# A change to a kernel

A Trainium2 kernel in Tile for eight cores. Each change is traced through the code before it is run; then its result is given, and at the end why.

## The inputs

From the reference program:

~~~python
D_MODEL = 1024
BATCH = 1
SEQ = 512
DEPTH = 1
CHUNK = 64
D_MIX = D_MODEL
D_A = D_MIX // 2
D_B = D_MIX - D_A
H_A = 8
DH_A = D_A // H_A
H_B = 8
DH_B = D_B // H_B
SGU_BLOCK = 128
Q_BLOCK = 128
D_FF = 2816
N_SUB = 3
OFF_Z_A = 0
OFF_Q = 2 * D_A
OFF_K = OFF_Q + D_B
OFF_V = OFF_K + D_B
OFF_F = OFF_V + D_B
N_IN = OFF_F + H_B
EPS = 1e-6
NEG_INF = -1e30
kernel_name = 'hybrid_sgu_fox_macaron_block'
_first_inputs = setup_float32
_narrow_inputs = setup_float32
_drawn_inputs = setup_float32
def setup_float32(seed: int = 0) -> dict:
    key = jax.random.key(0)
    ks = jax.random.split(key, 20)
    f32 = jnp.float32
    n = lambda k, shape, s: jax.random.normal(k, shape, f32) * s
    return {
        'x': n(ks[0], (BATCH, SEQ, D_MODEL), 1.0),
        'c': n(ks[1], (BATCH, D_MODEL), 1.0),
        'w_ada': n(ks[2], (DEPTH, D_MODEL, N_SUB * 3 * D_MODEL), 0.1 * D_MODEL ** -0.5),
        'b_ada': n(ks[3], (DEPTH, N_SUB * 3 * D_MODEL), 0.01),
        'norm_pre_g': 1.0 + n(ks[4], (DEPTH, N_SUB, D_MODEL), 0.02),
        'norm_post_g': 1.0 + n(ks[5], (DEPTH, N_SUB, D_MODEL), 0.02),
        'ffn_w_gate': n(ks[6], (DEPTH, 2, D_MODEL, D_FF), D_MODEL ** -0.5),
        'ffn_w_up': n(ks[7], (DEPTH, 2, D_MODEL, D_FF), D_MODEL ** -0.5),
        'ffn_w_down': n(ks[8], (DEPTH, 2, D_FF, D_MODEL), D_FF ** -0.5),
        'w_in': n(ks[9], (DEPTH, D_MODEL, N_IN), D_MODEL ** -0.5),
        'sgu_ln_g': 1.0 + n(ks[10], (DEPTH, D_A), 0.02),
        'sgu_ln_b': n(ks[11], (DEPTH, D_A), 0.02),
        'sgu_w': n(ks[12], (DEPTH, H_A, SGU_BLOCK, SGU_BLOCK), SGU_BLOCK ** -0.5),
        'sgu_b': 1.0 + n(ks[13], (DEPTH, H_A, SGU_BLOCK), 0.02),
        'fox_b_f': 2.0 + n(ks[14], (DEPTH, H_B), 0.5),
        'gnorm_a_g': 1.0 + n(ks[15], (DEPTH, D_A), 0.02),
        'gnorm_b_g': 1.0 + n(ks[16], (DEPTH, D_B), 0.02),
        'w_out': n(ks[17], (DEPTH, D_MIX, D_MODEL), D_MIX ** -0.5),
    }
def setup_float32(seed=0):
    import zlib
    import numpy as np
    out = dict(_first_inputs(seed))
    spreads = {}
    factors = {'norm_post_g': 2.973,
     'sgu_ln_g': 8.0,
     'sgu_ln_b': 8.0,
     'sgu_b': 7.465,
     'gnorm_a_g': 5.815,
     'gnorm_b_g': 5.674}
    for name, (base, spread) in spreads.items():
        noise = np.random.default_rng([zlib.crc32(name.encode()), seed]).standard_normal(out[name].shape)
        drawn = base * np.exp(spread * noise) if base else spread * noise
        out[name] = __import__('jax').numpy.asarray(drawn.astype(out[name].dtype))
    for name, factor in factors.items():
        out[name] = (out[name] * factor).astype(out[name].dtype)
    return out
def setup_float32(seed=0):
    out = dict(_narrow_inputs(seed))
    wider = {'sgu_ln_g': 6.95, 'sgu_ln_b': 6.8, 'sgu_b': 6.5, 'gnorm_a_g': 4.9, 'gnorm_b_g': 4.91}
    for name, times in wider.items():
        mean = out[name].mean()
        out[name] = (mean + times * (out[name] - mean)).astype(out[name].dtype)
    return out
def setup_float32(seed=0):
    import zlib
    import numpy as np
    out = dict(_drawn_inputs(seed))
    spreads = {}
    factors = {}
    for name, (base, spread) in spreads.items():
        noise = np.random.default_rng([zlib.crc32(name.encode()), seed]).standard_normal(out[name].shape)
        drawn = base * np.exp(spread * noise) if base else spread * noise
        out[name] = __import__('jax').numpy.asarray(drawn.astype(out[name].dtype))
    for name, factor in factors.items():
        out[name] = (out[name] * factor).astype(out[name].dtype)
    return out
def setup_inputs():
    return {k: jnp.asarray(v).astype(jnp.bfloat16) for k, v in setup_float32(0).items()}
~~~

## The kernel

This version passes the check below.

~~~python
from concourse import mybir, dve_ops
import concourse.bass as bass
AF = mybir.ActivationFunctionType
OP = mybir.AluOpType
AX = mybir.AxisListType
BF = mybir.dt.bfloat16
F32 = mybir.dt.float32
ALL = ("core_a", "core_b", "hbm")
GRP = [list(range(8))]
EPS = 1e-6
NCH = 2
CT = 512 // NCH
OWN = CT // 8
NT = CT // 128
FW = OWN * 8
INFO = mybir.DependencyInfo(mybir.DependencyClass.Sync, mybir.DependencyReason.DATA)
def input_shard_spec():
    return {
        "c": (None, ALL),
        "w_ada": (None, ALL, None),
        "ffn_w_gate": (None, None, None, ALL),
        "ffn_w_up": (None, None, None, ALL),
        "ffn_w_down": (None, None, ALL, None),
        "sgu_ln_g": (None, ALL),
        "sgu_ln_b": (None, ALL),
        "sgu_w": (None, ALL, None, None),
        "sgu_b": (None, ALL, None),
        "fox_b_f": (None, ALL),
    }
def kernel(tc, ins, outs):
    nc = tc.nc
    PE, ACT, DVE, POOL, SP = nc.tensor, nc.scalar, nc.vector, nc.gpsimd, nc.sync
    out = outs[0]
    from contextlib import ExitStack
    with ExitStack() as es:
        cp = es.enter_context(tc.sbuf_pool(name="const", bufs=1))
        wp = es.enter_context(tc.sbuf_pool(name="work", bufs=2))
        w1 = es.enter_context(tc.sbuf_pool(name="work1", bufs=1))
        ps_gu = es.enter_context(tc.psum_pool(name="psgu", bufs=3))
        ps_dn = es.enter_context(tc.psum_pool(name="psdn", bufs=2))
        ps_y = es.enter_context(tc.psum_pool(name="psy", bufs=1))
        ps_st = es.enter_context(tc.psum_pool(name="psst", bufs=1))
        ps_m = es.enter_context(tc.psum_pool(name="psm", bufs=1))
        def after(load, ins):
            tc.add_manual_dep(load.ins, ins.ins.name, INFO, reason="load order")
        ACT.preload_act_table_set("natural_log_exp_and_others")
        cT = cp.tile([128, 1], BF, name="cT")
        wada = cp.tile([128, 9216], BF, name="wada")
        vecn = cp.tile([128, 128], BF, name="vecn")
        xn = [cp.tile([128, 1024], BF, name=f"xn{t}") for t in range(4)]
        wg = [cp.tile([128, 8, 352], BF, name=f"wg{s}") for s in range(2)]
        wu = [cp.tile([128, 8, 352], BF, name=f"wu{s}") for s in range(2)]
        wd = [cp.tile([128, 3, 1024], BF, name=f"wd{s}") for s in range(2)]
        xo = cp.tile([8 * 8, 1024], BF, name="xo")
        FT = [(0, 128), (128, 128), (256, 96)]
        def load_x(t, e):
            return e.dma_start(out=xn[t][:], in_=ins["x"][0, t * 128:(t + 1) * 128, :])
        def load_gu(w, key, s, k0, k1, e):
            return e.dma_start(out=w[s][:, k0:k1, :], in_=ins[key][0, s, k0 * 128:k1 * 128, :].rearrange("(k p) f -> p k f", p=128))
        def load_d(s, part, e):
            if part == 0:
                return e.dma_start(out=wd[s][:, 0:2, :], in_=ins["ffn_w_down"][0, s, 0:256, :].rearrange("(k p) d -> p k d", p=128))
            return e.dma_start(out=wd[s][0:96, 2, :], in_=ins["ffn_w_down"][0, s, 256:352, :])
        ACT.dma_start(out=cT[:], in_=ins["c"][0, :].rearrange("(p o) -> p o", o=1))
        load_x(0, SP)
        load_x(1, SP)
        SP.dma_start(out=wada[:, 0:2048], in_=ins["w_ada"][0, :, 0:2048])
        ACT.dma_start(out=vecn[0:72, :], in_=ins["b_ada"][0, :].rearrange("(r c) -> r c", c=128))
        ACT.dma_start(out=vecn[72:96, :], in_=ins["norm_pre_g"][0].rearrange("s (r c) -> (s r) c", c=128))
        load_gu(wg, "ffn_w_gate", 0, 0, 4, SP)
        ident = cp.tile([128, 128], BF, name="ident")
        ones = cp.tile([1, 128], BF, name="ones")
        c10 = cp.tile([128, 128], BF, name="c10")
        blk = cp.tile([128, 128], BF, name="blk")
        maskn = cp.tile([128, 128], BF, name="maskn")
        tri = cp.tile([128, 128], F32, name="tri")
        onesf = cp.tile([128, 128], F32, name="onesf")
        epsf = cp.tile([128, 1], F32, name="epsf")
        POOL.memset(ident[:], 0.0)
        POOL.affine_select(ident[:], ident[:], [[-1, 128]], OP.not_equal, 1.0, base=0, channel_multiplier=1)
        POOL.memset(maskn[:], 0.0)
        POOL.affine_select(maskn[:], maskn[:], [[-1, 128]], OP.is_ge, -1e30, base=0, channel_multiplier=1)
        DVE.memset(onesf[:], 1.0)
        POOL.affine_select(tri[:], onesf[:], [[1, 128]], OP.is_ge, 0.0, base=0, channel_multiplier=-1)
        DVE.memset(ones[:], 1.0)
        DVE.memset(epsf[:], EPS)
        DVE.memset(c10[:], 2.0 ** -10)
        DVE.memset(blk[:], 0.0)
        DVE.memset(blk[0:64, 0:64], 2.0 ** -9)
        DVE.memset(blk[64:128, 64:128], 2.0 ** -9)
        def rsqrt(v, n, tag, scale=1.0):
            l = wp.tile([128, n], F32, name=f"rl{tag}")
            r = wp.tile([128, n], F32, name=f"rr{tag}")
            ACT.activation(l[:], v, AF.Ln, scale=scale, bias=epsf[:, 0:1])
            ACT.activation(r[:], l[:], AF.Exp, scale=-0.5)
            return r
        def sigmoid(o, x, scale=1.0):
            ACT.activation(o, x, AF.Exp, scale=-scale)
            ACT.activation(o, o, AF.Ln, bias=1.0)
            ACT.activation(o, o, AF.Exp, scale=-1.0)
        vecT = cp.tile([128, 128], F32, name="vecT")
        mods = cp.tile([128, 72], F32, name="mods")
        Ssc = [cp.tile([128, 8], F32, name=f"S{s}") for s in range(3)]
        Gsc = [cp.tile([128, 8], F32, name=f"G{s}") for s in range(3)]
        scb = cp.tile([128, 1], BF, name="scb")
        def ada(b0, b1, tag):
            n = b1 - b0
            mp = ps_m.tile([128, n], F32, name="m")
            for b in range(b0, b1):
                PE.matmul(mp[:, b - b0:b - b0 + 1], wada[:, b * 128:(b + 1) * 128], scb[:], start=True, stop=True)
            mine = cp.tile([128, n], F32, name=f"adam{tag}")
            allm = cp.tile([128, 8, n], F32, name=f"adaa{tag}")
            DVE.tensor_copy(mine[:], mp[:])
            with tc.collective(replica_groups=GRP, shared_outs=[allm[:]], sems=1, stream="a") as cc:
                k = cc.remote_dma_broadcast_einops(allm[:], mine[:], remote_sem=cc.sems[0], repeat="R p f -> S p R f")
                cc.wait_inc(cc.sems[0], k, acquire=[allm[:]])
            yield cc
            DVE.tensor_reduce(mods[:, b0:b1], allm[:].rearrange("p r f -> p f r"), AX.X, OP.add)
            DVE.tensor_add(mods[:, b0:b1], mods[:, b0:b1], vecT[:, b0:b1])
            yield
        def mod_scale(s):
            c0 = (s * 3 + 1) * 8
            DVE.scalar_tensor_tensor(Ssc[s][:], mods[:, c0:c0 + 8], 1.0, vecT[:, 72 + 8 * s:80 + 8 * s], OP.add, OP.mult)
        def mod_gate(s):
            c0 = (s * 3 + 2) * 8
            DVE.scalar_tensor_tensor(Gsc[s][:], mods[:, c0:c0 + 8], 1.0, vecT[:, 96 + 8 * s:104 + 8 * s], OP.add, OP.mult)
        def shift(s):
            return mods[:, s * 24:s * 24 + 8]
        th_c = cp.tile([128, 1], F32, name="th_c")
        sigmoid(th_c[:], cT[:])
        DVE.tensor_mul(scb[:], th_c[:], cT[:])
        hT0 = [cp.tile([128, 8, CT], BF, name=f"hT0_{ch}") for ch in range(NCH)]
        def xstat(ch):
            ssq = wp.tile([128, NT], F32, name="ssq")
            j0 = w1.tile([128, 1024], BF, name="junk0")
            j1 = w1.tile([128, 1024], BF, name="junk1")
            a, b = xn[ch * NT], xn[ch * NT + 1]
            ACT.activation(j0[:], a[:], AF.Square, accum_out=ssq[:, 0:1])
            DVE.custom_op(dve_ops.TENSOR_TENSOR_REDUCE, out=j1[:], in0=b[:], in1=b[:], s0=0.0, s1=1.0, accum_out=ssq[:, 1:2])
            r = rsqrt(ssq[:], NT, "x", 1.0 / 1024)
            ACT.activation(a[:], a[:], AF.Copy, scale=r[:, 0:1])
            DVE.tensor_scalar(b[:], b[:], r[:, 1:2], None, OP.mult)
        def xtrans(ch):
            tps = []
            for d4 in range(0, 8, 4):
                tp = ps_dn.tile([128, 4, CT], BF, name="dn")
                for t in range(NT):
                    for dd in range(4):
                        PE.transpose(tp[:, dd, t * 128:(t + 1) * 128], xn[ch * NT + t][:, (d4 + dd) * 128:(d4 + dd + 1) * 128], ident[:])
                tps.append(tp)
            return tps
        def xmod(ch, tps):
            for dt in range(8):
                src = tps[dt // 4][:, dt % 4, :]
                if dt % 2 == 0:
                    DVE.tensor_scalar(hT0[ch][:, dt, :], src, Ssc[0][:, dt:dt + 1], mods[:, dt:dt + 1], OP.mult, OP.add)
                else:
                    ACT.activation(hT0[ch][:, dt, :], src, AF.Identity, scale=Ssc[0][:, dt:dt + 1], bias=mods[:, dt:dt + 1])
        xstat(0)
        ga = ada(0, 16, "a")
        cca = next(ga)
        tps = xtrans(0)
        vps = ps_st.tile([128, 128], BF, name="st")
        PE.transpose(vps[:, 0:96], vecn[0:96, :], ident[0:96, 0:96])
        DVE.tensor_copy(vecT[:, 0:96], vps[:, 0:96])
        for l in (load_gu(wg, "ffn_w_gate", 0, 4, 8, SP), load_gu(wu, "ffn_w_up", 0, 0, 4, SP),
                  load_gu(wu, "ffn_w_up", 0, 4, 8, SP), load_x(2, SP), load_x(3, SP), load_d(0, 0, SP), load_d(0, 1, SP)):
            after(l, cca.last_trigger) if False else None
        next(ga)
        mod_scale(0)
        xmod(0, tps)
        vecm = cp.tile([32, 128], BF, name="vecm")
        SP.dma_start(out=vecm[0:24, :], in_=ins["norm_post_g"][0].rearrange("s (r c) -> (s r) c", c=128))
        SP.dma_start(out=vecm[24:32, 0:64], in_=ins["gnorm_b_g"][0, :].rearrange("(r c) -> r c", c=64))
        SP.dma_start(out=vecm[24:32, 64:128], in_=ins["gnorm_a_g"][0, :].rearrange("(r c) -> r c", c=64))
        pid = SP.partition_id()
        for ch in range(NCH):
            SP.dma_start(out=xo[ch * OWN:(ch + 1) * OWN, :], in_=ins["x"][0, bass.ds(pid * OWN + ch * CT, OWN), :])
        SP.dma_start(out=wada[:, 2048:5632], in_=ins["w_ada"][0, :, 2048:5632])
        SP.dma_start(out=wada[:, 5632:9216], in_=ins["w_ada"][0, :, 5632:9216])
        win = cp.tile([128, 8, 321], BF, name="win")
        wsn = cp.tile([128, 128], BF, name="wsn")
        lng = cp.tile([128, 64], BF, name="lng")
        lnb = cp.tile([128, 64], BF, name="lnb")
        sgub = cp.tile([1, 128], BF, name="sgub")
        bfb = cp.tile([128, 1], BF, name="bfb")
        wout = cp.tile([128, 8, 1024], BF, name="wout")
        wsT = cp.tile([128, 128], BF, name="wsT")
        def loads_mix(dep):
            wsrc = ins["w_in"][0]
            ls = []
            ls.append(SP.dma_start(out=win[:, :, 320:321], in_=wsrc[:, bass.ds(pid + 2560, 1)].rearrange("(k p) f -> p k f", p=128)))
            for j, off in ((3, 512), (4, 2048), (0, 1024), (1, 0), (2, 1536)):
                ls.append(SP.dma_start(out=win[:, :, j * 64:(j + 1) * 64], in_=wsrc[:, bass.ds(pid * 64 + off, 64)].rearrange("(k p) f -> p k f", p=128)))
            ls.append(SP.dma_start(out=wsn[:], in_=ins["sgu_w"][0, 0]))
            ls.append(SP.dma_start(out=lng[:], in_=ins["sgu_ln_g"][0:1, :].to_broadcast([128, 64])))
            ls.append(SP.dma_start(out=lnb[:], in_=ins["sgu_ln_b"][0:1, :].to_broadcast([128, 64])))
            ls.append(SP.dma_start(out=sgub[:], in_=ins["sgu_b"][0]))
            ls.append(SP.dma_start(out=bfb[:], in_=ins["fox_b_f"][0:1, :].to_broadcast([128, 1])))
            after(ls[0], dep)
        def loads_out(half, dep):
            for q in range(half * 4, half * 4 + 4, 2):
                for p0, r0 in ((64, 0), (0, 512)):
                    l = SP.dma_start(out=wout[p0:p0 + 64, q:q + 2, :], in_=ins["w_out"][0, r0 + q * 64:r0 + (q + 2) * 64, :].rearrange("(r c) d -> c r d", c=64))
                    after(l, dep)
        def loads_ffn2(which, dep):
            if which == 0:
                ls = [load_gu(wg, "ffn_w_gate", 1, 0, 4, SP), load_gu(wg, "ffn_w_gate", 1, 4, 8, SP)]
            elif which == 1:
                ls = [load_gu(wu, "ffn_w_up", 1, 0, 4, SP), load_gu(wu, "ffn_w_up", 1, 4, 8, SP)]
            else:
                ls = [load_d(1, 0, SP), load_d(1, 1, SP)]
            for l in ls:
                after(l, dep)
        def ffn(s, ch, rhs, gate_first=False):
            actT = wp.tile([128, 3, CT], BF, name="actT")
            gus = {}
            def mm(ft, j):
                f0, fm = FT[ft]
                if ft not in gus:
                    gus[ft] = ps_gu.tile([128, 2, CT], F32, name="gu")
                w = (wg, wu)[j][s]
                for k in range(8):
                    m = PE.matmul(gus[ft][0:fm, j, :], w[:, k, f0:f0 + fm], rhs(k), start=k == 0, stop=k == 7)
                return m
            def act(ft):
                fm = FT[ft][1]
                gu = gus[ft]
                th = wp.tile([128, CT], F32, name="th")
                gt = wp.tile([128, CT], F32, name="gt")
                sigmoid(th[0:fm, :], gu[0:fm, 0, :])
                DVE.tensor_mul(gt[0:fm, :], th[0:fm, :], gu[0:fm, 0, :])
                DVE.tensor_mul(actT[0:fm, ft, :], gt[0:fm, :], gu[0:fm, 1, :])
            if gate_first:
                for ft in range(3):
                    mm(ft, 0)
                for ft in range(3):
                    m = mm(ft, 1)
                    act(ft)
                    yield m
            else:
                for ft in range(3):
                    mm(ft, 0)
                    yield None
                    m = mm(ft, 1)
                    act(ft)
                    yield m
            part = wp.tile([128, 8, 8, OWN], BF, name="part")
            recv = wp.tile([128, 8, FW], BF, name="recv")
            for dp in range(4):
                dn = ps_dn.tile([128, 2, CT], F32, name="dn")
                for j in range(2):
                    dt = dp * 2 + j
                    for ft, (f0, fm) in enumerate(FT):
                        m = PE.matmul(dn[:, j, :], wd[s][0:fm, ft, dt * 128:(dt + 1) * 128], actT[0:fm, ft, :], start=ft == 0, stop=ft == 2)
                o = part[:, :, dp * 2:dp * 2 + 2, :].rearrange("p s t c -> p t s c")
                i = dn[:].rearrange("p t (s c) -> p t s c", c=OWN)
                if dp % 2 == 0:
                    e = ACT.activation(o, i, AF.Copy)
                else:
                    e = DVE.tensor_copy(o, i)
                if dp < 3:
                    yield m
            with tc.collective(replica_groups=GRP, shared_outs=[recv[:]], sems=1, stream=ch) as cc:
                k = cc.remote_dma_broadcast_einops(recv[:], part[:].rearrange("p s t c -> p s (t c)"), remote_sem=cc.sems[0], rearrange="R p S f -> S p R f")
                cc.wait_inc(cc.sems[0], k, acquire=[recv[:]])
            recvs[(s, ch)] = recv
            yield e
        recvs = {}
        def bc_tok(v8):
            return v8.unsqueeze(2).to_broadcast([128, 8, OWN])
        def bc_dt(r):
            return r.unsqueeze(1).to_broadcast([128, 8, OWN])
        def colsum(sq, lhs):
            st = ps_st.tile([128, OWN], F32, name="st")
            for dt in range(8):
                PE.matmul(st[:], lhs[:], sq[:, dt, :], start=dt == 0, stop=dt == 7)
            return st
        def reduce_recv(s, ch):
            y = ps_y.tile([128, 8, OWN], F32, name="y")
            for r in range(8):
                PE.matmul(y[:].rearrange("p t c -> p (t c)"), ident[:], recvs[(s, ch)][:, r, :], start=r == 0, stop=r == 7)
            return y
        xcur = {}
        hgs = {}
        def exchange(s, ch, y, cmat, half):
            x = xcur[(s, ch)]
            sq = wp.tile([128, 8, OWN], BF, name="sq")
            yG = wp.tile([128, 8, OWN], F32, name="yG")
            ACT.activation(sq[:], y[:], AF.Square)
            DVE.scalar_tensor_tensor(yG[:], y[:], half, bc_tok(Gsc[s][:]), OP.mult, OP.mult)
            yield
            st = colsum(sq, cmat)
            yield
            r = rsqrt(st[:], OWN, "n")
            t = wp.tile([128, 8, OWN], F32, name="yt")
            DVE.tensor_mul(t[:], yG[:], bc_dt(r[:]))
            if s == 2:
                xb = wp.tile([128, 8, OWN], BF, name="xb")
                DVE.tensor_add(xb[:], t[:], x[:])
                yield
                op_ = ps_m.tile([OWN, 1024], BF, name="m")
                for dt in range(8):
                    PE.transpose(op_[:, dt * 128:(dt + 1) * 128], xb[:, dt, :], ident[:])
                ob = w1.tile([OWN, 1024], BF, name="ob")
                ACT.activation(ob[:, 0:512], op_[:, 0:512], AF.Copy)
                DVE.tensor_copy(ob[:, 512:1024], op_[:, 512:1024])
                og = w1.tile([OWN, 8, 1024], BF, name="og")
                with tc.collective(replica_groups=GRP, shared_outs=[og[:]], sems=1, stream=ch) as cc:
                    k = cc.remote_dma_broadcast_einops(og[:], ob[:], remote_sem=cc.sems[0], repeat="R p f -> S p R f")
                    cc.wait_inc(cc.sems[0], k, acquire=[og[:]])
                SP.dma_start(out=out[0, ch * CT:(ch + 1) * CT, :].rearrange("(r c) d -> c r d", c=OWN), in_=og[:])
                yield
                return
            xnew = wp.tile([128, 8, OWN], F32, name=f"xnew{s % 2}")
            DVE.tensor_add(xnew[:], t[:], x[:])
            xcur[(s + 1, ch)] = xnew
            sq2 = wp.tile([128, 8, OWN], BF, name="sq")
            xS = wp.tile([128, 8, OWN], F32, name="xS")
            ACT.activation(sq2[:], xnew[:], AF.Square)
            DVE.tensor_mul(xS[:], xnew[:], bc_tok(Ssc[s + 1][:]))
            yield
            st = colsum(sq2, c10)
            yield
            r = rsqrt(st[:], OWN, "n")
            t = wp.tile([128, 8, OWN], F32, name="yt")
            DVE.tensor_mul(t[:], xS[:], bc_dt(r[:]))
            h = wp.tile([128, 8, OWN], BF, name="h")
            last = DVE.tensor_add(h[:], t[:], bc_tok(shift(s + 1)))
            hg = wp.tile([128, 8, FW], BF, name=f"hg{s}")
            with tc.collective(replica_groups=GRP, shared_outs=[hg[:]], sems=1, stream=ch) as cc:
                if s == 0:
                    k = cc.remote_dma_broadcast_einops(hg[:], h[:], remote_sem=cc.sems[0], repeat="R p t c -> S p t (R c)")
                else:
                    k = cc.remote_dma_broadcast_einops(hg[:], h[:].rearrange("p t c -> p (t c)"), remote_sem=cc.sems[0], repeat="R p f -> S p R f")
                cc.wait_inc(cc.sems[0], k, acquire=[hg[:]])
            hgs[(s + 1, ch)] = hg[:] if s == 0 else hg[:].rearrange("p r (t c) -> p r t c", c=OWN)
            yield last
        kT = cp.tile([64, 512], BF, name="kT")
        vat = cp.tile([128, 4, 64], BF, name="vat")
        ncb = cp.tile([128, 512], F32, name="ncb")
        lf = cp.tile([128, 4], F32, name="lf")
        ys = {}
        def gelu(x, shape, p0, p1, tag):
            sq = wp.tile(shape, F32, name=f"gs{tag}")
            z = wp.tile(shape, F32, name=f"gz{tag}")
            g = wp.tile(shape, F32, name=f"gg{tag}")
            ACT.activation(sq[p0:p1], x, AF.Square)
            DVE.tensor_scalar(sq[p0:p1], sq[p0:p1], 0.044715, 1.0, OP.mult, OP.add)
            DVE.tensor_mul(z[p0:p1], sq[p0:p1], x)
            sigmoid(z[p0:p1], z[p0:p1], 2 * 0.7978845608028654)
            DVE.tensor_mul(g[p0:p1], z[p0:p1], x)
            return g
        def mixer(ch):
            hg = hgs[(1, ch)]
            tb = ch * CT
            T0 = ch * NT
            nat = ps_m.tile([128, NT, 129], F32, name="m")
            for t in range(NT):
                for k in range(8):
                    PE.matmul(nat[:, t, :], hg[:, k, t * 128:(t + 1) * 128], win[:, k, 192:321], start=k == 0, stop=k == 7)
            qu = ps_gu.tile([128, CT], F32, name="gu")
            for k in range(8):
                PE.matmul(qu[:], win[:, k, 0:128], hg[:, k, :], start=k == 0, stop=k == 7)
            kp = ps_gu.tile([64, CT], F32, name="gu")
            for k in range(8):
                PE.matmul(kp[:], win[:, k, 128:192], hg[:, k, :], start=k == 0, stop=k == 7)
            fx = wp.tile([128, NT], F32, name="fx")
            ax = wp.tile([128, NT], F32, name="ax")
            DVE.tensor_scalar(fx[:], nat[:, :, 128], bfb[:, 0:1], None, OP.add)
            DVE.scalar_tensor_tensor(ax[:], fx[:], -1.0, fx[:], OP.mult, OP.max)
            ACT.activation(ax[:], ax[:], AF.Exp, scale=-1.0)
            ACT.activation(ax[:], ax[:], AF.Ln, bias=1.0)
            DVE.scalar_tensor_tensor(lf[:, T0:T0 + NT], fx[:], 0.0, ax[:], OP.min, OP.subtract)
            gv = gelu(nat[:, :, 0:64], [128, NT, 64], 0, 128, "v")
            DVE.tensor_copy(vat[:, T0:T0 + NT, :], nat[:, :, 64:128])
            vst = wp.tile([128, 2, NT], F32, name="vst")
            vsq = w1.tile([128, NT, 64], F32, name="vsq")
            DVE.tensor_reduce(vst[:, 0, :], gv[:], AX.X, OP.add)
            DVE.tensor_mul(vsq[:], gv[:], gv[:])
            DVE.tensor_reduce(vst[:, 1, :], vsq[:], AX.X, OP.add)
            vall = wp.tile([128, 8, 2 * NT], F32, name="vall")
            with tc.collective(replica_groups=GRP, shared_outs=[vall[:]], sems=1, stream=ch) as cc:
                k = cc.remote_dma_broadcast_einops(vall[:], vst[:].rearrange("p a b -> p (a b)"), remote_sem=cc.sems[0], repeat="R p f -> S p R f")
                cc.wait_inc(cc.sems[0], k, acquire=[vall[:]])
            yield
            cb = ps_dn.tile([128, NT, 128], F32, name="dn")
            for t in range(NT):
                for tt in range(t + 1):
                    PE.matmul(cb[:, t, :], lf[:, T0 + tt:T0 + tt + 1].to_broadcast([128, 128]), (tri if tt == t else onesf)[:], start=tt == 0, stop=tt == t)
            if ch == 0:
                DVE.tensor_scalar(ncb[:, 0:CT], cb[:].rearrange("p t i -> p (t i)"), -1.0, None, OP.mult)
            else:
                DVE.tensor_scalar(ncb[:, tb:tb + CT], cb[:].rearrange("p t i -> p (t i)"), -1.0, ncb[:, tb - 1:tb], OP.mult, OP.add)
            qT = wp.tile([64, CT], BF, name="qT")
            ACT.activation(qT[:], qu[0:64, :], AF.Copy, scale=0.125)
            DVE.tensor_copy(kT[:, tb:tb + CT], kp[:])
            gu_ = gelu(qu[64:128, :], [128, CT], 64, 128, "u")
            yield
            Y = wp.tile([128, CT], BF, name="Y")
            Ps = []
            for t in range(NT):
                T = T0 + t
                n = 128 * (T + 1)
                S = ps_dn.tile([128, 512], F32, name="dn")
                PE.matmul(S[:, 0:n], qT[:, t * 128:(t + 1) * 128], kT[:, 0:n], start=True, stop=False)
                PE.matmul(S[:, n - 128:n], ident[:], maskn[:], start=False, stop=True)
                Sx = wp.tile([128, 512], F32, name="Sx")
                mx = wp.tile([128, 1], F32, name="mx")
                rs = wp.tile([128, 1], F32, name="rs")
                DVE.custom_op(dve_ops.TENSOR_TENSOR_REDUCE_ADD_MAX, out=Sx[:, 0:n], in0=S[:, 0:n], in1=ncb[:, 0:n], s0=-3e38, s1=1.0, accum_out=mx[:])
                DVE.tensor_scalar(mx[:], mx[:], -1.0, None, OP.mult)
                P = wp.tile([128, 512], BF, name="P")
                ACT.activation(P[:, 0:n], Sx[:, 0:n], AF.Exp, bias=mx[:], accum_out=rs[:])
                Ps.append((P, rs))
            for t in range(NT):
                n = 128 * (T0 + t + 1)
                P, rs = Ps[t]
                DVE.reciprocal(rs[:], rs[:])
                DVE.tensor_scalar(P[:, 0:n], P[:, 0:n], rs[:], None, OP.mult)
            yield
            yb = ps_m.tile([64, CT], F32, name="m")
            PTs = []
            for t in range(NT):
                T = T0 + t
                P, rs = Ps[t]
                pt = ps_gu.tile([128, 4, 128], BF, name="gu")
                for b in range(T + 1):
                    PE.transpose(pt[:, b, :], P[:, b * 128:(b + 1) * 128], ident[:])
                PT = wp.tile([128, 4, 128], BF, name="PT")
                ACT.activation(PT[:, 0:T + 1, :], pt[:, 0:T + 1, :], AF.Copy)
                PTs.append(PT)
            for t in range(NT):
                T = T0 + t
                for b in range(T + 1):
                    PE.matmul(yb[:, t * 128:(t + 1) * 128], vat[:, b, :], PTs[t][:, b, :], start=b == 0, stop=b == T)
            DVE.tensor_copy(Y[0:64, :], yb[:])
            sv = wp.tile([128, 2, NT], F32, name="sv")
            DVE.tensor_reduce(sv[:].rearrange("p a b -> p (a b)"), vall[:].rearrange("p r f -> p f r"), AX.X, OP.add)
            mu = wp.tile([128, NT], F32, name="mu")
            m2 = wp.tile([128, NT], F32, name="m2")
            va = wp.tile([128, NT], F32, name="va")
            DVE.tensor_scalar(mu[:], sv[:, 0, :], 1.0 / 512, None, OP.mult)
            DVE.tensor_mul(m2[:], mu[:], mu[:])
            DVE.scalar_tensor_tensor(va[:], sv[:, 1, :], 1.0 / 512, m2[:], OP.mult, OP.subtract)
            DVE.tensor_scalar(va[:], va[:], 0.0, None, OP.max)
            rv = rsqrt(va[:], NT, "x")
            vl = w1.tile([128, NT, 64], F32, name="vl")
            vb = wp.tile([128, NT, 64], BF, name="vb")
            for t in range(NT):
                DVE.tensor_scalar(vl[:, t, :], gv[:, t, :], mu[:, t:t + 1], rv[:, t:t + 1], OP.subtract, OP.mult)
            DVE.tensor_mul(vl[:], vl[:], lng[:].unsqueeze(1).to_broadcast([128, NT, 64]))
            DVE.tensor_add(vb[:], vl[:], lnb[:].unsqueeze(1).to_broadcast([128, NT, 64]))
            gate = ps_dn.tile([128, NT, 128], F32, name="dn")
            for t in range(NT):
                PE.matmul(gate[64:128, t, :], vb[:, t, :], wsT[:], start=True, stop=False)
                PE.matmul(gate[64:128, t, :], ones[0:1, 0:64], sgub[:], start=False, stop=True)
            DVE.tensor_mul(Y[64:128, :], gu_[64:128], gate[64:128].rearrange("p t i -> p (t i)"))
            Yr = wp.tile([128, 8, OWN], BF, name="Yr")
            with tc.collective(replica_groups=GRP, shared_outs=[Yr[:]], sems=1, stream=ch) as cc:
                k = cc.remote_dma_broadcast_einops(Yr[:], Y[:].rearrange("p (s c) -> p s c", c=OWN), remote_sem=cc.sems[0], rearrange="R p S c -> S p R c")
                cc.wait_inc(cc.sems[0], k, acquire=[Yr[:]])
            yield
            sq = wp.tile([128, 8, OWN], BF, name="sq")
            yg = wp.tile([128, 8, OWN], F32, name="yG")
            ACT.activation(sq[:], Yr[:], AF.Square)
            st = colsum(sq, blk)
            DVE.tensor_mul(yg[:], Yr[:], bc_tok(gnT[:]))
            r = rsqrt(st[:], OWN, "n")
            yn = wp.tile([128, 8, OWN], BF, name="yn")
            DVE.tensor_mul(yn[:], yg[:], bc_dt(r[:]))
            yield
            y = ps_y.tile([128, 8, OWN], F32, name="y")
            for dt in range(8):
                for R in range(8):
                    PE.matmul(y[:, dt, :], wout[:, R, dt * 128:(dt + 1) * 128], yn[:, R, :], start=R == 0, stop=R == 7)
            ys[ch] = y
            yield
        def run(g, n=1):
            v = None
            for _ in range(n):
                v = next(g, None)
            return v
        gnT = cp.tile([128, 8], F32, name="gnT")
        f0 = ffn(0, 0, lambda k: hT0[0][:, k, :], gate_first=True)
        run(f0, 1)
        xstat(1)
        tps1 = xtrans(1)
        run(f0, 1)
        xmod(1, tps1)
        run(f0, 1)
        xop = ps_m.tile([128, 8, 64], BF, name="m")
        for dt in range(8):
            PE.transpose(xop[:, dt, :], xo[:, dt * 128:(dt + 1) * 128], ident[0:64, 0:64])
        for ch in range(NCH):
            x0 = cp.tile([128, 8, OWN], F32, name=f"x0_{ch}")
            DVE.tensor_copy(x0[:], xop[:, :, ch * OWN:(ch + 1) * OWN])
            xcur[(0, ch)] = x0
        vps2 = ps_st.tile([128, 32], BF, name="st")
        PE.transpose(vps2[:], vecm[:], ident[0:32, 0:32])
        DVE.tensor_copy(vecT[:, 96:120], vps2[:, 0:24])
        DVE.tensor_copy(gnT[:], vps2[:, 24:32])
        d0 = run(f0, 4)
        loads_mix(d0)
        gb = ada(16, 72, "b")
        run(gb)
        f1 = ffn(0, 1, lambda k: hT0[1][:, k, :])
        run(f1, 2)
        run(gb)
        mod_gate(0)
        mod_scale(1)
        run(f1, 1)
        y0 = reduce_recv(0, 0)
        e0 = exchange(0, 0, y0, c10, 0.5)
        run(e0)
        run(f1, 1)
        run(e0, 2)
        run(f1, 2)
        run(e0, 1)
        last = run(e0, 1)
        mod_gate(1)
        mod_scale(2)
        mod_gate(2)
        d1 = run(f1, 4)
        wps = ps_m.tile([128, 128], BF, name="m")
        PE.transpose(wps[:], wsn[:], ident[:])
        DVE.tensor_copy(wsT[:], wps[:])
        DVE.memset(wsT[64:128, 0:64], 0.0)
        loads_out(0, d1)
        loads_out(1, d1)
        m0 = mixer(0)
        run(m0, 2)
        y1 = reduce_recv(0, 1)
        e1 = exchange(0, 1, y1, c10, 0.5)
        run(e1, 1)
        run(m0, 1)
        run(e1, 1)
        run(m0, 1)
        run(e1, 2)
        last = run(e1, 1)
        loads_ffn2(0, last)
        loads_ffn2(1, last)
        loads_ffn2(2, last)
        run(m0, 2)
        e0 = exchange(1, 0, ys[0], c10, 1.0)
        run(e0, 1)
        m1 = mixer(1)
        run(m1, 1)
        run(e0, 1)
        run(m1, 1)
        run(e0, 2)
        run(m1, 1)
        run(e0, 2)
        run(m1, 1)
        f0 = ffn(1, 0, lambda k: hgs[(2, 0)][:, :, k, :])
        run(f0, 2)
        run(m1, 1)
        run(f0, 2)
        run(m1, 1)
        e1 = exchange(1, 1, ys[1], c10, 1.0)
        run(e1, 1)
        run(f0, 1)
        run(e1, 2)
        run(f0, 1)
        run(e1, 1)
        run(f0, 1)
        run(e1, 2)
        run(f0, 3)
        f1 = ffn(1, 1, lambda k: hgs[(2, 1)][:, :, k, :])
        run(f1, 3)
        y0 = reduce_recv(1, 0)
        e0 = exchange(2, 0, y0, c10, 0.5)
        run(e0, 1)
        run(f1, 1)
        run(e0, 2)
        run(f1, 2)
        run(e0, 2)
        run(f1, 4)
        y1 = reduce_recv(1, 1)
        e1 = exchange(2, 1, y1, c10, 0.5)
        run(e1, 6)
~~~

## The check

Each version is built for the chip and then run in the instruction-level simulator with its race detector on. The run must end, and the outputs must be finite and agree with the reference within bounds. A version can fail by a data race, a semaphore race, a deadlock, NaN or inf, wrong values, a read of memory that it has not written, or a refusal by the build. The simulator fills memory that was never written with NaN and refuses most reads of bytes that still belong to an earlier tile. Tile gives a tile its slot at its first write; tiles of one tag take their slots in the order in which the code first writes them, while other ready work may be reordered; a deadlock over slots is found when the kernel is built.

## Change 1, to the kernel above

~~~diff
--- before.py
+++ after.py
@@ -8,7 +8,7 @@
 ALL = ("core_a", "core_b", "hbm")
 GRP = [list(range(8))]
 EPS = 1e-6
-NCH = 2
+NCH = 4
 CT = 512 // NCH
 OWN = CT // 8
 NT = CT // 128
@@ -68,6 +68,7 @@
         ACT.dma_start(out=vecn[0:72, :], in_=ins["b_ada"][0, :].rearrange("(r c) -> r c", c=128))
         ACT.dma_start(out=vecn[72:96, :], in_=ins["norm_pre_g"][0].rearrange("s (r c) -> (s r) c", c=128))
         load_gu(wg, "ffn_w_gate", 0, 0, 4, SP)
+        load_gu(wg, "ffn_w_gate", 0, 4, 8, SP)
         ident = cp.tile([128, 128], BF, name="ident")
         ones = cp.tile([1, 128], BF, name="ones")
         c10 = cp.tile([128, 128], BF, name="c10")
@@ -110,11 +111,11 @@
                 PE.matmul(mp[:, b - b0:b - b0 + 1], wada[:, b * 128:(b + 1) * 128], scb[:], start=True, stop=True)
             mine = cp.tile([128, n], F32, name=f"adam{tag}")
             allm = cp.tile([128, 8, n], F32, name=f"adaa{tag}")
-            DVE.tensor_copy(mine[:], mp[:])
+            cpy = DVE.tensor_copy(mine[:], mp[:])
             with tc.collective(replica_groups=GRP, shared_outs=[allm[:]], sems=1, stream="a") as cc:
                 k = cc.remote_dma_broadcast_einops(allm[:], mine[:], remote_sem=cc.sems[0], repeat="R p f -> S p R f")
                 cc.wait_inc(cc.sems[0], k, acquire=[allm[:]])
-            yield cc
+            yield cpy
             DVE.tensor_reduce(mods[:, b0:b1], allm[:].rearrange("p r f -> p f r"), AX.X, OP.add)
             DVE.tensor_add(mods[:, b0:b1], mods[:, b0:b1], vecT[:, b0:b1])
             yield
@@ -130,54 +131,55 @@
         sigmoid(th_c[:], cT[:])
         DVE.tensor_mul(scb[:], th_c[:], cT[:])
         hT0 = [cp.tile([128, 8, CT], BF, name=f"hT0_{ch}") for ch in range(NCH)]
-        def xstat(ch):
-            ssq = wp.tile([128, NT], F32, name="ssq")
-            j0 = w1.tile([128, 1024], BF, name="junk0")
-            j1 = w1.tile([128, 1024], BF, name="junk1")
-            a, b = xn[ch * NT], xn[ch * NT + 1]
-            ACT.activation(j0[:], a[:], AF.Square, accum_out=ssq[:, 0:1])
-            DVE.custom_op(dve_ops.TENSOR_TENSOR_REDUCE, out=j1[:], in0=b[:], in1=b[:], s0=0.0, s1=1.0, accum_out=ssq[:, 1:2])
-            r = rsqrt(ssq[:], NT, "x", 1.0 / 1024)
-            ACT.activation(a[:], a[:], AF.Copy, scale=r[:, 0:1])
-            DVE.tensor_scalar(b[:], b[:], r[:, 1:2], None, OP.mult)
-        def xtrans(ch):
-            tps = []
-            for d4 in range(0, 8, 4):
-                tp = ps_dn.tile([128, 4, CT], BF, name="dn")
-                for t in range(NT):
-                    for dd in range(4):
-                        PE.transpose(tp[:, dd, t * 128:(t + 1) * 128], xn[ch * NT + t][:, (d4 + dd) * 128:(d4 + dd + 1) * 128], ident[:])
-                tps.append(tp)
-            return tps
-        def xmod(ch, tps):
+        def xstat(t):
+            ssq = wp.tile([128, 1], F32, name="ssq")
+            a = xn[t]
+            if t % 2 == 0:
+                j0 = w1.tile([128, 1024], BF, name="junk0")
+                ACT.activation(j0[:], a[:], AF.Square, accum_out=ssq[:])
+            else:
+                j1 = w1.tile([128, 1024], BF, name="junk1")
+                DVE.custom_op(dve_ops.TENSOR_TENSOR_REDUCE, out=j1[:], in0=a[:], in1=a[:], s0=0.0, s1=1.0, accum_out=ssq[:])
+            r = rsqrt(ssq[:], 1, "x", 1.0 / 1024)
+            DVE.tensor_scalar(a[:], a[:], r[:, 0:1], None, OP.mult)
+        def xtrans(t):
+            tp = ps_gu.tile([128, 8, 128], BF, name="gu")
             for dt in range(8):
-                src = tps[dt // 4][:, dt % 4, :]
+                PE.transpose(tp[:, dt, :], xn[t][:, dt * 128:(dt + 1) * 128], ident[:])
+            return tp
+        def xmod(t, tp):
+            ch, o = t // NT, (t % NT) * 128
+            for dt in range(8):
+                dst = hT0[ch][:, dt, o:o + 128]
                 if dt % 2 == 0:
-                    DVE.tensor_scalar(hT0[ch][:, dt, :], src, Ssc[0][:, dt:dt + 1], mods[:, dt:dt + 1], OP.mult, OP.add)
+                    DVE.tensor_scalar(dst, tp[:, dt, :], Ssc[0][:, dt:dt + 1], mods[:, dt:dt + 1], OP.mult, OP.add)
                 else:
-                    ACT.activation(hT0[ch][:, dt, :], src, AF.Identity, scale=Ssc[0][:, dt:dt + 1], bias=mods[:, dt:dt + 1])
+                    ACT.activation(dst, tp[:, dt, :], AF.Identity, scale=Ssc[0][:, dt:dt + 1], bias=mods[:, dt:dt + 1])
+        pid = SP.partition_id()
         xstat(0)
         ga = ada(0, 16, "a")
-        cca = next(ga)
-        tps = xtrans(0)
-        vps = ps_st.tile([128, 128], BF, name="st")
+        adam_a = next(ga)
+        vps = ps_dn.tile([128, 128], BF, name="dn")
         PE.transpose(vps[:, 0:96], vecn[0:96, :], ident[0:96, 0:96])
         DVE.tensor_copy(vecT[:, 0:96], vps[:, 0:96])
-        for l in (load_gu(wg, "ffn_w_gate", 0, 4, 8, SP), load_gu(wu, "ffn_w_up", 0, 0, 4, SP),
-                  load_gu(wu, "ffn_w_up", 0, 4, 8, SP), load_x(2, SP), load_x(3, SP), load_d(0, 0, SP), load_d(0, 1, SP)):
-            after(l, cca.last_trigger) if False else None
+        tps = [xtrans(0)]
+        xstat(1)
+        tps.append(xtrans(1))
         next(ga)
         mod_scale(0)
-        xmod(0, tps)
+        xmod(0, tps[0])
+        xmod(1, tps[1])
         vecm = cp.tile([32, 128], BF, name="vecm")
-        SP.dma_start(out=vecm[0:24, :], in_=ins["norm_post_g"][0].rearrange("s (r c) -> (s r) c", c=128))
-        SP.dma_start(out=vecm[24:32, 0:64], in_=ins["gnorm_b_g"][0, :].rearrange("(r c) -> r c", c=64))
-        SP.dma_start(out=vecm[24:32, 64:128], in_=ins["gnorm_a_g"][0, :].rearrange("(r c) -> r c", c=64))
-        pid = SP.partition_id()
+        ls = [load_gu(wu, "ffn_w_up", 0, 0, 4, SP), load_gu(wu, "ffn_w_up", 0, 4, 8, SP), load_x(2, SP), load_x(3, SP),
+              load_d(0, 0, SP), load_d(0, 1, SP),
+              SP.dma_start(out=wada[:, 2048:5632], in_=ins["w_ada"][0, :, 2048:5632]),
+              SP.dma_start(out=vecm[0:24, :], in_=ins["norm_post_g"][0].rearrange("s (r c) -> (s r) c", c=128)),
+              SP.dma_start(out=vecm[24:32, 0:64], in_=ins["gnorm_b_g"][0, :].rearrange("(r c) -> r c", c=64)),
+              SP.dma_start(out=vecm[24:32, 64:128], in_=ins["gnorm_a_g"][0, :].rearrange("(r c) -> r c", c=64))]
         for ch in range(NCH):
-            SP.dma_start(out=xo[ch * OWN:(ch + 1) * OWN, :], in_=ins["x"][0, bass.ds(pid * OWN + ch * CT, OWN), :])
-        SP.dma_start(out=wada[:, 2048:5632], in_=ins["w_ada"][0, :, 2048:5632])
-        SP.dma_start(out=wada[:, 5632:9216], in_=ins["w_ada"][0, :, 5632:9216])
+            ls.append(SP.dma_start(out=xo[ch * OWN:(ch + 1) * OWN, :], in_=ins["x"][0, bass.ds(pid * OWN + ch * CT, OWN), :]))
+        for l in ls:
+            after(l, adam_a)
         win = cp.tile([128, 8, 321], BF, name="win")
         wsn = cp.tile([128, 128], BF, name="wsn")
         lng = cp.tile([128, 64], BF, name="lng")
@@ -267,19 +269,23 @@
             recvs[(s, ch)] = recv
             yield e
         recvs = {}
+        ybank = ps_y.tile([128, NCH, 8, OWN], F32, name="y")
+        stbank = ps_st.tile([128, 8, OWN], F32, name="st")
+        stn = [0]
         def bc_tok(v8):
             return v8.unsqueeze(2).to_broadcast([128, 8, OWN])
         def bc_dt(r):
             return r.unsqueeze(1).to_broadcast([128, 8, OWN])
         def colsum(sq, lhs):
-            st = ps_st.tile([128, OWN], F32, name="st")
+            st = stbank[:, stn[0] % 8, :]
+            stn[0] += 1
             for dt in range(8):
-                PE.matmul(st[:], lhs[:], sq[:, dt, :], start=dt == 0, stop=dt == 7)
+                PE.matmul(st, lhs[:], sq[:, dt, :], start=dt == 0, stop=dt == 7)
             return st
         def reduce_recv(s, ch):
-            y = ps_y.tile([128, 8, OWN], F32, name="y")
+            y = ybank[:, ch, :, :]
             for r in range(8):
-                PE.matmul(y[:].rearrange("p t c -> p (t c)"), ident[:], recvs[(s, ch)][:, r, :], start=r == 0, stop=r == 7)
+                PE.matmul(y.rearrange("p t c -> p (t c)"), ident[:], recvs[(s, ch)][:, r, :], start=r == 0, stop=r == 7)
             return y
         xcur = {}
         hgs = {}
@@ -287,12 +293,12 @@
             x = xcur[(s, ch)]
             sq = wp.tile([128, 8, OWN], BF, name="sq")
             yG = wp.tile([128, 8, OWN], F32, name="yG")
-            ACT.activation(sq[:], y[:], AF.Square)
-            DVE.scalar_tensor_tensor(yG[:], y[:], half, bc_tok(Gsc[s][:]), OP.mult, OP.mult)
+            ACT.activation(sq[:], y, AF.Square)
+            DVE.scalar_tensor_tensor(yG[:], y, half, bc_tok(Gsc[s][:]), OP.mult, OP.mult)
             yield
             st = colsum(sq, cmat)
             yield
-            r = rsqrt(st[:], OWN, "n")
+            r = rsqrt(st, OWN, "n")
             t = wp.tile([128, 8, OWN], F32, name="yt")
             DVE.tensor_mul(t[:], yG[:], bc_dt(r[:]))
             if s == 2:
@@ -322,7 +328,7 @@
             yield
             st = colsum(sq2, c10)
             yield
-            r = rsqrt(st[:], OWN, "n")
+            r = rsqrt(st, OWN, "n")
             t = wp.tile([128, 8, OWN], F32, name="yt")
             DVE.tensor_mul(t[:], xS[:], bc_dt(r[:]))
             h = wp.tile([128, 8, OWN], BF, name="h")
@@ -466,116 +472,100 @@
             ACT.activation(sq[:], Yr[:], AF.Square)
             st = colsum(sq, blk)
             DVE.tensor_mul(yg[:], Yr[:], bc_tok(gnT[:]))
-            r = rsqrt(st[:], OWN, "n")
+            r = rsqrt(st, OWN, "n")
             yn = wp.tile([128, 8, OWN], BF, name="yn")
             DVE.tensor_mul(yn[:], yg[:], bc_dt(r[:]))
             yield
-            y = ps_y.tile([128, 8, OWN], F32, name="y")
+            y = ybank[:, ch, :, :]
             for dt in range(8):
                 for R in range(8):
                     PE.matmul(y[:, dt, :], wout[:, R, dt * 128:(dt + 1) * 128], yn[:, R, :], start=R == 0, stop=R == 7)
             ys[ch] = y
             yield
-        def run(g, n=1):
+        def run(g, n=99):
             v = None
             for _ in range(n):
-                v = next(g, None)
+                w = next(g, None)
+                if w is None:
+                    break
+                v = w
             return v
         gnT = cp.tile([128, 8], F32, name="gnT")
-        f0 = ffn(0, 0, lambda k: hT0[0][:, k, :], gate_first=True)
-        run(f0, 1)
-        xstat(1)
-        tps1 = xtrans(1)
-        run(f0, 1)
-        xmod(1, tps1)
-        run(f0, 1)
-        xop = ps_m.tile([128, 8, 64], BF, name="m")
-        for dt in range(8):
-            PE.transpose(xop[:, dt, :], xo[:, dt * 128:(dt + 1) * 128], ident[0:64, 0:64])
-        for ch in range(NCH):
-            x0 = cp.tile([128, 8, OWN], F32, name=f"x0_{ch}")
-            DVE.tensor_copy(x0[:], xop[:, :, ch * OWN:(ch + 1) * OWN])
-            xcur[(0, ch)] = x0
-        vps2 = ps_st.tile([128, 32], BF, name="st")
-        PE.transpose(vps2[:], vecm[:], ident[0:32, 0:32])
-        DVE.tensor_copy(vecT[:, 96:120], vps2[:, 0:24])
-        DVE.tensor_copy(gnT[:], vps2[:, 24:32])
-        d0 = run(f0, 4)
-        loads_mix(d0)
-        gb = ada(16, 72, "b")
-        run(gb)
-        f1 = ffn(0, 1, lambda k: hT0[1][:, k, :])
-        run(f1, 2)
-        run(gb)
+        def small_vecs():
+            xop = ps_m.tile([128, 8, 64], BF, name="m")
+            for dt in range(8):
+                PE.transpose(xop[:, dt, :], xo[:, dt * 128:(dt + 1) * 128], ident[0:64, 0:64])
+            for ch in range(NCH):
+                x0 = cp.tile([128, 8, OWN], F32, name=f"x0_{ch}")
+                DVE.tensor_copy(x0[:], xop[:, :, ch * OWN:(ch + 1) * OWN])
+                xcur[(0, ch)] = x0
+            vps2 = ps_dn.tile([128, 32], BF, name="dn")
+            PE.transpose(vps2[:], vecm[:], ident[0:32, 0:32])
+            DVE.tensor_copy(vecT[:, 96:120], vps2[:, 0:24])
+            DVE.tensor_copy(gnT[:], vps2[:, 24:32])
+        def all_of(g):
+            v = None
+            for w in g:
+                v = w or v
+            return v
+        def h0(ch):
+            return lambda k: hT0[ch][:, k, :]
+        def h2(ch):
+            return lambda k: hgs[(2, ch)][:, :, k, :]
+        a0 = all_of(ffn(0, 0, h0(0)))
+        wa = SP.dma_start(out=wada[:, 5632:9216], in_=ins["w_ada"][0, :, 5632:9216])
+        xstat(2)
+        tps = [xtrans(2)]
+        xstat(3)
+        tps.append(xtrans(3))
+        xmod(2, tps[0])
+        xmod(3, tps[1])
+        a1 = all_of(ffn(0, 1, h0(1)))
+        after(wa, a0)
+        loads_mix(a0)
+        small_vecs()
+        gb = ada(16, 44, "b")
+        run(gb, 1)
+        run(gb, 1)
         mod_gate(0)
         mod_scale(1)
-        run(f1, 1)
-        y0 = reduce_recv(0, 0)
-        e0 = exchange(0, 0, y0, c10, 0.5)
-        run(e0)
-        run(f1, 1)
-        run(e0, 2)
-        run(f1, 2)
-        run(e0, 1)
-        last = run(e0, 1)
-        mod_gate(1)
-        mod_scale(2)
-        mod_gate(2)
-        d1 = run(f1, 4)
+        def ex(s, ch):
+            y = reduce_recv(s // 2, ch) if s != 1 else ys[ch]
+            return all_of(exchange(s, ch, y, c10, 1.0 if s == 1 else 0.5))
+        ex(0, 0)
+        a2 = all_of(ffn(0, 2, h0(2)))
         wps = ps_m.tile([128, 128], BF, name="m")
         PE.transpose(wps[:], wsn[:], ident[:])
         DVE.tensor_copy(wsT[:], wps[:])
         DVE.memset(wsT[64:128, 0:64], 0.0)
-        loads_out(0, d1)
-        loads_out(1, d1)
-        m0 = mixer(0)
-        run(m0, 2)
-        y1 = reduce_recv(0, 1)
-        e1 = exchange(0, 1, y1, c10, 0.5)
-        run(e1, 1)
-        run(m0, 1)
-        run(e1, 1)
-        run(m0, 1)
-        run(e1, 2)
-        last = run(e1, 1)
-        loads_ffn2(0, last)
-        loads_ffn2(1, last)
-        loads_ffn2(2, last)
-        run(m0, 2)
-        e0 = exchange(1, 0, ys[0], c10, 1.0)
-        run(e0, 1)
-        m1 = mixer(1)
-        run(m1, 1)
-        run(e0, 1)
-        run(m1, 1)
-        run(e0, 2)
-        run(m1, 1)
-        run(e0, 2)
-        run(m1, 1)
-        f0 = ffn(1, 0, lambda k: hgs[(2, 0)][:, :, k, :])
-        run(f0, 2)
-        run(m1, 1)
-        run(f0, 2)
-        run(m1, 1)
-        e1 = exchange(1, 1, ys[1], c10, 1.0)
-        run(e1, 1)
-        run(f0, 1)
-        run(e1, 2)
-        run(f0, 1)
-        run(e1, 1)
-        run(f0, 1)
-        run(e1, 2)
-        run(f0, 3)
-        f1 = ffn(1, 1, lambda k: hgs[(2, 1)][:, :, k, :])
-        run(f1, 3)
-        y0 = reduce_recv(1, 0)
-        e0 = exchange(2, 0, y0, c10, 0.5)
-        run(e0, 1)
-        run(f1, 1)
-        run(e0, 2)
-        run(f1, 2)
-        run(e0, 2)
-        run(f1, 4)
-        y1 = reduce_recv(1, 1)
-        e1 = exchange(2, 1, y1, c10, 0.5)
-        run(e1, 6)
+        ex(0, 1)
+        loads_out(0, a2)
+        a3 = all_of(ffn(0, 3, h0(3)))
+        loads_out(1, a3)
+        gc = ada(44, 72, "c")
+        run(gc, 1)
+        m0 = all_of(mixer(0))
+        ex(0, 2)
+        run(gc, 1)
+        mod_gate(1)
+        mod_scale(2)
+        mod_gate(2)
+        m1 = all_of(mixer(1))
+        e = ex(0, 3)
+        loads_ffn2(0, e)
+        ex(1, 0)
+        all_of(mixer(2))
+        e = ex(1, 1)
+        loads_ffn2(1, e)
+        loads_ffn2(2, e)
+        all_of(ffn(1, 0, h2(0)))
+        all_of(mixer(3))
+        ex(1, 2)
+        all_of(ffn(1, 1, h2(1)))
+        ex(2, 0)
+        ex(1, 3)
+        all_of(ffn(1, 2, h2(2)))
+        ex(2, 1)
+        all_of(ffn(1, 3, h2(3)))
+        ex(2, 2)
+        ex(2, 3)
~~~

### Trace

1. Hunks in order.
- `NCH` 2 to 4: CT=128, OWN=16, NT=1, FW=128; it resizes nearly every work tile and makes four chunks.
- Second half of `wg[0]` is loaded early.
- `ada` yields its DVE copy instead of the collective.
- `xstat/xtrans/xmod` work per 128-token tile; the transposes move to tag "gu" and `vps` to tag "dn".
- The early loads get `after(l, adam_a)`; `pid` is taken earlier.
- `ybank` and `stbank` are single tiles in psy and psst, sliced by chunk and by `stn[0] % 8`.
- `exchange` and `mixer` take those slices.
- `run` changes; `all_of` drains a generator; the driver is rewritten for four chunks, with three `ada` calls (0–16, 16–44, 44–72).

2. PSUM sizes. The pools have 3+2+1+1+1 = 8 buffers. Does any tile exceed a bank? `ybank` is 4·8·16·4 = 2048 B, exactly one. `stbank` is 8·16·4 = 512 B. The "gu" transpose tile is 8·128·2 = 2048 B. `S` is 512·4 = 2048 B. All stay at eight banks.

3. `wg` halves: k 0..4 and 4..8 of slot 0 are each loaded once; the old second-half load in the removed tuple is gone. `wu[0]`, `wd[0]`, `xn[2]`, `xn[3]` are all in the new `ls`. `wada` columns: 0:2048 early, 2048:5632 in `ls`, 5632:9216 as `wa`. `ada(16,44)` reads 2048..5632 and `ada(44,72)` reads 5632..9216, so all bytes have a writer traced earlier.

4. `mods` coverage. `mod_gate(0)` reads 16:24, `mod_scale(1)` 32:40, `shift(1)` 24:32: all below 44. `mod_gate(1)` reads 40:48, after the second `run(gc, 1)`. `vecT[:, 96:120]` comes from `small_vecs()`, called before `mod_gate(0)`. Names are written before they are read.

5. `after` directions. `after(wa, a0)`: `a0` is the last truthy yield of `ffn(0,0)`, its copy `e`, traced before `wa`. `adam_a` is the DVE copy of `mine`, which needs only `wada[:, 0:2048]` and `scb`; none of the loads that wait on it feed it. `ex(0, 3)` returns `last`, a DVE add, for `loads_ffn2`. No cycle here.

6. Shared accumulation bank. Could chunk b's `start` spoil chunk a? Per the Trainium skill on PSUM, a first matmul clears the bits of the whole bank, not the data, so a finished slice keeps its sums. Only an open group would suffer. Within `reduce_recv` and `colsum` each group's eight matmuls are traced consecutively into one tile, and Tile keeps two TensorE writes in one bank in queue order, while it serializes a reader on another engine. Finished slices therefore survive.

7. Tags with two slots in `work`: what is live across four chunks? `recv` first. Writes in order: (0,0), (0,1), then `ex(0,0)` reads (0,0); (0,2); `ex(0,1)` reads (0,1); (0,3). The third write follows the last read of the first, and the fourth likewise. In the second FFN: (1,0) follows `ex(0,2)`, (1,1) follows `ex(0,3)`; (1,2) follows `ex(2,0)`; (1,3) follows `ex(2,1)`. This tag fits two slots.

8. `hg0`: written by `ex(0,0)` and `ex(0,1)`; `mixer(0)` reads the first before `ex(0,2)`, and `mixer(1)` reads the second before `ex(0,3)`. `hg1`: `ex(1,0)`, `ex(1,1)`, then `ffn(1,0)` reads, then `ex(1,2)`; `ffn(1,1)` reads, then `ex(1,3)`. Both fit.

9. `xnew0`: the tile is `xnew = wp.tile([128, 8, OWN], F32, name=f"xnew{s % 2}")` in a pool with `bufs=2`, and `xcur[(s + 1, ch)] = xnew` keeps it for the residual of the next sub-layer. Its last reader is `DVE.tensor_add(xnew[:], t[:], x[:])` in `exchange(1, ch)`. Driver order is `ex(0,0)`, `ex(0,1)`, `mixer(0)`, `ex(0,2)`, `mixer(1)`, `ex(0,3)`, `ex(1,0)`.
- Trip 1, `ex(0,0)`: slot A, held until `ex(1,0)`.
- Trip 2, `ex(0,1)`: slot B, held until `ex(1,1)`.
- Trip 3, `ex(0,2)`: no slot until A is released, by a read inside `ex(1,0)`, two `ex` calls later.
With two chunks only two were ever live; now four are needed.

10. Can the scheduler run `ex(1,0)` ahead and free A? `ys[0]` comes from `mixer(0)`, which does not need `ex(0,2)`, so data alone would permit it. Tag order has to be tested. `ex(0,2)` first writes `sq`, then `yG`, `yt`, `xnew0`, then `sq2`, also tag "sq", by `ACT.activation(sq2[:], xnew[:], AF.Square)`. That `sq2` needs the third `xnew0`. `ex(1,0)` starts with its own `sq`, later in tag "sq". Tiles of one tag are first written in code order, so `ex(1,0)`'s `sq` waits for `ex(0,2)`'s `sq2`. Its `colsum`, `rsqrt`, `yt` and the final read of `xcur[(1, 0)]` all hang on that `sq`. The cycle: third `xnew0` → release of first `xnew0` → `ex(1,0)` add → `ex(1,0)` `sq` → `ex(0,2)` `sq2` → third `xnew0`. Reordering cannot break it.

11. The same shape repeats in `xnew1`: `ex(1,0)`, `ex(1,1)`, `ex(1,2)` write it, and the last reader of the first, `ex(2,0)`, comes after `ex(1,2)`. That is a second, later cycle.

12. Remaining places. `x0_{ch}` lives in bufs=1 under four separate names, so it is not affected. Mixer with NT=1: `nat` is [128,1,129], `S[:, n-128:n]` is the diagonal block, `ncb[:, tb-1:tb]` is written by the preceding chunk. Tag "x" in `rsqrt` is [128,1] in both users. Work tiles shrink, so SBUF space is not in question. Whether five collective streams are allowed is not shown by the printed lines.

13. Weighing: the operands, coverage and bank sharing traced above hold. The slot cycle on `xnew0` is certain on every schedule and is met while the build allocates slots, before any value could be compared. The forecast is a deadlock found at build.

Verdict before the run: it deadlocks (chance of passing: 4 in 100).

### Result

The version deadlocked.

~~~text
concourse.bass_interp.DeadlockException: Deadlock detected!
Tile xnew0_1247 (needed by I-1248, InstTensorTensor from kernel.py::322) is waiting for a slot of tag 'xnew0' (without tag= or offset=, a tile's tag is its name) of pool 'work' (bufs=2); all of that tag's slots are held by xnew0_669, xnew0_838.
If the tiles on a line above must be live at the same time, raise bufs= for their tag or give some of them another tag.
Core 0, ins I-1251, InstActivation from kernel.py::326 deadlocked waiting for instruction I-1248, InstTensorTensor from kernel.py::322 to complete in instruction I-1251
Core 0, ins I-1252, InstTensorTensor from kernel.py::327 deadlocked waiting for instruction I-1248, InstTensorTensor from kernel.py::322 to complete in instruction I-1252
Core 0, ins I-1253, InstMatmult from kernel.py::283 deadlocked waiting for instruction I-1251, InstActivation from kernel.py::326 to complete in instruction I-1253
Core 0, ins I-1254, InstMatmult from kernel.py::283 deadlocked waiting for instruction I-1251, InstActivation from kernel.py::326 to complete in instruction I-1254
Core 0, ins I-1254, InstMatmult from kernel.py::283 deadlocked waiting for instruction I-1253, InstMatmult from kernel.py::283 to start in instruction I-1254
Core 0, ins I-1255, InstMatmult from kernel.py::283 deadlocked waiting for instruction I-1254, InstMatmult from kernel.py::283 to start in instruction I-1255
Core 0, ins I-1257, InstMatmult from kernel.py::283 deadlocked waiting for instr
~~~

## Trying a fix

Steps 9 and 10 found it: `xnew0_1247`, the third, waits at I-1248 while `xnew0_669` and `xnew0_838` hold both slots until `exchange(1, 0)` and `exchange(1, 1)`. Step 11 found the same slip in `xnew1`. A repair needs one residual slot per chunk and parity.

~~~diff
--- before.py
+++ after.py
@@ -319,5 +319,5 @@
                 yield
                 return
-            xnew = wp.tile([128, 8, OWN], F32, name=f"xnew{s % 2}")
+            xnew = w1.tile([128, 8, OWN], F32, name=f"xnew{s % 2}_{ch}")
             DVE.tensor_add(xnew[:], t[:], x[:])
             xcur[(s + 1, ch)] = xnew
~~~

Eight names, each written once, never wait for a slot, so both residual cycles vanish. They take 8 · 512 = 4096 bytes per partition where two tags of two slots took 2048. `recv`, `hg0` and `hg1` keep at most two live tiles. The deadlock hid everything after the build: five collective streams, shared PSUM banks, shorter remote runs of 32 and 8 bytes, and the values. The traced dependencies look sound, so passing is likelier than not. Chance of passing: 77 in 100.

The patched version passed the check.

The run confirms that the xnew names cure the fault at its source and that the whole version then passes; it was not run on a chip. No overlap and no part of the change is given up, only 2048 bytes per partition more. "one residual slot per chunk and parity" is more than `xnew1` needs: three suffice, since `ex(2, 0)` precedes `ex(1, 3)`. The `xnew1` half was not tested alone.

## Why change 1 failed

The deciding rule is stated under the check: a tile gets its slot at its first write, and tiles of one tag are first written in code order. It closes both ends of the cycle, in the residual's tag and in tag "sq". Before the change the same line was safe: with `NCH = 2` only two tiles of each residual tag were ever live, which is what `bufs=2` holds.

On a chip. The build stops while the instructions are being ordered, so no program exists and nothing reaches a chip.

The trace in hindsight. The forecast was right. Step 9 decided it, and step 10 supplied the closing link through tag "sq". The message prints one half of that link, the wait of `sq2` for the third `xnew0`; that the `sq` of `ex(1, 0)` waits for `sq2` follows from the tag rule and is not in the printed lines.

Step 12's "Work tiles shrink" is too wide: `Sx` and `P` keep 512 columns and `PT` keeps 4 by 128. None of these grows.

Step 6 rests partly on a guess: it takes consecutive tracing and queue order to keep chunks' groups apart in `ybank` and `stbank`, without testing whether the scheduler may interleave two groups on TensorE. It also passes over the mixer's `y`, whose 64 matmuls go into `ybank` too. The deadlock settles nothing there, nor the stream count that step 12 leaves open; the patched version keeps the shared banks and the five streams, and it passed.

Step 11's second cycle, on `xnew1` (three live at `ex(1, 2)`), never showed in a run; the patched version removes it with the same new name.

To carry over. When a change raises the number of chunks in flight, count for each tile of a shared tag that tile and the later ones written before its last read, and compare that with `bufs`. Where the count is larger, check whether that last read depends on the waiting write, through data or through the order of another tag; if it does, and the tag's other slots are all held in the same way, the build deadlocks.
